# Attention transposes rotate over three PSUM banks, the value product keeps one bank, and each engine's step order in the attention pairs changes

A Trainium2 kernel in raw Bass, reviewed for correctness before it was run.

## The reference

~~~python
import jax, jax.numpy as jnp
from jax import lax
import numpy as np
D_MODEL = 1024
BATCH = 1
SEQ = 1024
DEPTH = 2
CHUNK = 64
HEAD_DIM = 64
N_MIXERS = 2
SWA_Q_HEADS = 16
SWA_KV_HEADS = 4
SWA_WINDOW = 128
SWA_WIN_CHUNKS = SWA_WINDOW // CHUNK
FOX_HEADS = 16
FOX_QBLOCK = 128
D_FF = -(-8 * D_MODEL // (3 * 256)) * 256
ROPE_THETA = 10000.0
RMS_EPS = 1e-6
NEG_INF = -1e30
N_A_LAYERS = (DEPTH + 1) // 2
N_B_LAYERS = DEPTH // 2
kernel_name = "hybrid_swa_sink_fox_trunk"
def _rmsnorm(x, g):
    xf = x.astype(jnp.float32)
    y = xf * lax.rsqrt(jnp.mean(xf * xf, axis=-1, keepdims=True) + RMS_EPS)
    return (y * g.astype(jnp.float32)).astype(x.dtype)
def _rope_tables(seq_len):
    half = HEAD_DIM // 2
    inv_freq = ROPE_THETA ** (-jnp.arange(half, dtype=jnp.float32) / half)
    ang = jnp.arange(seq_len, dtype=jnp.float32)[:, None] * inv_freq[None, :]
    return jnp.cos(ang), jnp.sin(ang)
def _rope(t, cos, sin):
    half = HEAD_DIM // 2
    tf = t.astype(jnp.float32)
    t1, t2 = tf[..., :half], tf[..., half:]
    c = cos[None, :, None, :]
    s = sin[None, :, None, :]
    return jnp.concatenate([t1 * c - t2 * s, t2 * c + t1 * s], axis=-1).astype(t.dtype)
def _chunk_band(t, n_back):
    pad = ((0, 0),) * (t.ndim - 2)
    parts = []
    for p in range(n_back, 0, -1):
        parts.append(jnp.pad(t, ((0, 0), (p, 0)) + pad)[:, :-p])
    parts.append(t)
    return jnp.concatenate(parts, axis=2)
def _swa_sink_mixer(h, w_in, sinks, w_out, cos, sin):
    B, S, _ = h.shape
    nc = S // CHUNK
    G = SWA_Q_HEADS // SWA_KV_HEADS
    n_back = SWA_WIN_CHUNKS - 1
    qkv = h @ w_in
    q, k, v = jnp.split(qkv, [SWA_Q_HEADS * HEAD_DIM, (SWA_Q_HEADS + SWA_KV_HEADS) * HEAD_DIM], axis=-1)
    q = _rope(q.reshape(B, S, SWA_Q_HEADS, HEAD_DIM), cos, sin)
    k = _rope(k.reshape(B, S, SWA_KV_HEADS, HEAD_DIM), cos, sin)
    v = v.reshape(B, S, SWA_KV_HEADS, HEAD_DIM)
    q = q.reshape(B, nc, CHUNK, SWA_KV_HEADS, G, HEAD_DIM)
    kb = _chunk_band(k.reshape(B, nc, CHUNK, SWA_KV_HEADS, HEAD_DIM), n_back)
    vb = _chunk_band(v.reshape(B, nc, CHUNK, SWA_KV_HEADS, HEAD_DIM), n_back)
    logits = jnp.einsum('bcqhgd,bckhd->bchgqk', q, kb,
                        preferred_element_type=jnp.float32) * (HEAD_DIM ** -0.5)
    back = n_back - jnp.arange(SWA_WIN_CHUNKS * CHUNK) // CHUNK
    valid = jnp.arange(nc)[:, None] >= back[None, :]
    logits = jnp.where(valid[None, :, None, None, None, :], logits, NEG_INF)
    sink = jnp.broadcast_to(sinks.astype(jnp.float32).reshape(1, 1, SWA_KV_HEADS, G, 1, 1),
                            logits.shape[:-1] + (1,))
    probs = jax.nn.softmax(jnp.concatenate([logits, sink], axis=-1), axis=-1)[..., :-1]
    o = jnp.einsum('bchgqk,bckhd->bcqhgd', probs.astype(vb.dtype), vb)
    return o.reshape(B, S, SWA_Q_HEADS * HEAD_DIM) @ w_out
def _fox_mixer(h, w_in, f_bias, w_out):
    B, S, _ = h.shape
    HD = FOX_HEADS * HEAD_DIM
    nq = S // FOX_QBLOCK
    proj = h @ w_in
    q, k, v, f_logit = jnp.split(proj, [HD, 2 * HD, 3 * HD], axis=-1)
    q = q.reshape(B, S, FOX_HEADS, HEAD_DIM)
    k = k.reshape(B, S, FOX_HEADS, HEAD_DIM)
    v = v.reshape(B, S, FOX_HEADS, HEAD_DIM)
    log_f = jax.nn.log_sigmoid(f_logit.astype(jnp.float32) + f_bias.astype(jnp.float32))
    cum = jnp.cumsum(log_f, axis=1)
    cum_k = cum.transpose(0, 2, 1)
    q_blocks = q.reshape(B, nq, FOX_QBLOCK, FOX_HEADS, HEAD_DIM).transpose(1, 0, 2, 3, 4)
    c_blocks = cum.reshape(B, nq, FOX_QBLOCK, FOX_HEADS).transpose(1, 0, 3, 2)
    k_pos = jnp.arange(S)
    scale = HEAD_DIM ** -0.5
    def block(args):
        qb, cb, i = args
        s = jnp.einsum('bqhd,bkhd->bhqk', qb, k, preferred_element_type=jnp.float32) * scale
        s = s + cb[..., None] - cum_k[:, :, None, :]
        q_pos = i * FOX_QBLOCK + jnp.arange(FOX_QBLOCK)
        s = jnp.where((k_pos[None, :] <= q_pos[:, None])[None, None], s, NEG_INF)
        p = jax.nn.softmax(s, axis=-1)
        return jnp.einsum('bhqk,bkhd->bqhd', p.astype(v.dtype), v)
    o = lax.map(block, (q_blocks, c_blocks, jnp.arange(nq)))
    o = o.transpose(1, 0, 2, 3, 4).reshape(B, S, HD)
    return o @ w_out
def _swiglu(h, w_gate_up, w_down):
    gu = h @ w_gate_up
    g, u = jnp.split(gu, 2, axis=-1)
    return (jax.nn.silu(g) * u) @ w_down
def setup_inputs(seed: int = 0) -> dict:
    key = jax.random.key(seed)
    ks = jax.random.split(key, 16)
    f32 = jnp.float32
    D = D_MODEL
    swa_in_w = (SWA_Q_HEADS + 2 * SWA_KV_HEADS) * HEAD_DIM
    fox_in_w = 3 * FOX_HEADS * HEAD_DIM + FOX_HEADS
    x = jax.random.normal(ks[0], (BATCH, SEQ, D), f32)
    norm_mix = 1.0 + 0.05 * jax.random.normal(ks[1], (DEPTH, D), f32)
    norm_ffn = 1.0 + 0.05 * jax.random.normal(ks[2], (DEPTH, D), f32)
    swa_w_in = jax.random.normal(ks[3], (N_A_LAYERS, D, swa_in_w), f32) * D ** -0.5
    swa_sinks = jax.random.normal(ks[4], (N_A_LAYERS, SWA_Q_HEADS), f32)
    swa_w_out = jax.random.normal(ks[5], (N_A_LAYERS, SWA_Q_HEADS * HEAD_DIM, D), f32) * (SWA_Q_HEADS * HEAD_DIM) ** -0.5
    fox_w_in = jax.random.normal(ks[6], (N_B_LAYERS, D, fox_in_w), f32) * D ** -0.5
    fox_f_bias = (jnp.linspace(1.0, 6.0, FOX_HEADS, dtype=f32)[None, :]
                  + 0.1 * jax.random.normal(ks[7], (N_B_LAYERS, FOX_HEADS), f32))
    fox_w_out = jax.random.normal(ks[8], (N_B_LAYERS, FOX_HEADS * HEAD_DIM, D), f32) * (FOX_HEADS * HEAD_DIM) ** -0.5
    ffn_w_gate_up = jax.random.normal(ks[9], (DEPTH, D, 2 * D_FF), f32) * D ** -0.5
    ffn_w_down = jax.random.normal(ks[10], (DEPTH, D_FF, D), f32) * D_FF ** -0.5
    norm_final = 1.0 + 0.05 * jax.random.normal(ks[11], (D,), f32)
    return {"x": x, "norm_mix": norm_mix, "norm_ffn": norm_ffn,
            "swa_w_in": swa_w_in, "swa_sinks": swa_sinks, "swa_w_out": swa_w_out,
            "fox_w_in": fox_w_in, "fox_f_bias": fox_f_bias, "fox_w_out": fox_w_out,
            "ffn_w_gate_up": ffn_w_gate_up, "ffn_w_down": ffn_w_down,
            "norm_final": norm_final}
def reference(x, norm_mix, norm_ffn, swa_w_in, swa_sinks, swa_w_out,
              fox_w_in, fox_f_bias, fox_w_out, ffn_w_gate_up, ffn_w_down, norm_final):
    cos, sin = _rope_tables(x.shape[1])
    for i in range(DEPTH):
        h = _rmsnorm(x, norm_mix[i])
        j = i // N_MIXERS
        if i % N_MIXERS == 0:
            mix = _swa_sink_mixer(h, swa_w_in[j], swa_sinks[j], swa_w_out[j], cos, sin)
        else:
            mix = _fox_mixer(h, fox_w_in[j], fox_f_bias[j], fox_w_out[j])
        x = x + mix.astype(x.dtype)
        h = _rmsnorm(x, norm_ffn[i])
        x = x + _swiglu(h, ffn_w_gate_up[i], ffn_w_down[i]).astype(x.dtype)
    return _rmsnorm(x, norm_final)
_drawn_inputs = setup_inputs
def setup_inputs(seed=0):
    import zlib
    import numpy as np
    out = dict(_drawn_inputs(seed))
    spreads = {}
    factors = {'swa_sinks': 8.0}
    for name, (base, spread) in spreads.items():
        noise = np.random.default_rng([zlib.crc32(name.encode()), seed]).standard_normal(out[name].shape)
        drawn = base * np.exp(spread * noise) if base else spread * noise
        out[name] = __import__('jax').numpy.asarray(drawn.astype(out[name].dtype))
    for name, factor in factors.items():
        out[name] = (out[name] * factor).astype(out[name].dtype)
    return out
~~~

## The kernel before

This version passed the check below.

Parts that the change does not touch are left out, as marked.

~~~python
import numpy as np
from contextlib import ExitStack
import concourse.bass as bass
from concourse import mybir
FP32 = mybir.dt.float32
F32R = mybir.dt.float32r
BF16 = mybir.dt.bfloat16
ALU = mybir.AluOpType
ACT = mybir.ActivationFunctionType
AX = mybir.AxisListType
P = 128
SEQ = 1024
D = 1024
KD = D // P
TT = SEQ // P
HALF = SEQ // 2
HD = 64
CHUNK = 64
SWA_Q, SWA_KV = 16, 4
GQ = SWA_Q // SWA_KV
FOX_H = 16
D_FF = 2816
FT = D_FF // P
FF_GROUPS = (8, 7, 7)
SWA_IN = (SWA_Q + 2 * SWA_KV) * HD // P
FOX_IN = 3 * FOX_H * HD // P
EPS = 1e-6
SCALE = HD ** -0.5
BIG = 1e30
def trunk(nc, x, norm_mix, norm_ffn, swa_w_in, swa_sinks, swa_w_out, fox_w_in, fox_f_bias, fox_w_out,
          w_gate_up, w_down, norm_final, rope, masks, out):
    ctx = ExitStack()
    with ctx:
# ... lines 34 to 105 left out
        psum = nc.alloc_psum_tensor("psum", [P, 8 * HALF], FP32)
        bank = [psum[:, i * HALF:(i + 1) * HALF] for i in range(8)]
        x_scr = nc.dram_tensor("x_scr", [P, KD, SEQ], FP32).ap()
        swa_qkv = nc.dram_tensor("swa_qkv", [SWA_IN * P, SEQ], FP32).ap()
        fox_qkv = nc.dram_tensor("fox_qkv", [FOX_IN * P, SEQ], FP32).ap()
        cum_scr = nc.dram_tensor("cum_scr", [FOX_H, SEQ], FP32).ap()
        def sem(name):
            return ctx.enter_context(nc.semaphore(name))
# ... lines 114 to 159 left out
        C_F0 = C_O0 + KD
        C_A1 = C_F0 + 2 * FT + KD * len(FF_GROUPS)
        C_O1 = C_A1 + FOX_IN
        C_F1 = C_O1 + KD
        C_END = C_F1 + 2 * FT + KD * len(FF_GROUPS)
        def wait(eng, s, value):
            if not (isinstance(value, int) and value <= 0):
                eng.wait_ge(s, value)
        def ff_phases(c0):
            c, t, found = c0, 0, []
            for n in FF_GROUPS:
                found.append((c, c + 2 * n, t, n))
                c, t = c + 2 * n + KD, t + n
            return found
        def half(h):
            return slice(h * HALF, (h + 1) * HALF)
        def apart(eng):
            eng.nop(nofuse=True)
        block = ctx.enter_context(nc.Block())
        class Attention:
            def __init__(self, name):
# ... lines 181 to 187 left out
                self.max_done = sem(f"{name}_max_done")
                self.exp_done = sem(f"{name}_exp_done")
                self.sum_done = sem(f"{name}_sum_done")
                self.inv_done = sem(f"{name}_inv_done")
                self.norm_done = sem(f"{name}_norm_done")
                self.t_done = sem(f"{name}_t_done")
                self.ph_done = sem(f"{name}_ph_done")
                self.t_free = sem(f"{name}_t_free")
                self.pv_done = sem(f"{name}_pv_done")
                self.oh_done = sem(f"{name}_oh_done")
                self.o_free = sem(f"{name}_o_free")
                self.fills = [1 if i < 4 else 2 for i in range(TT)] if self.fox else [2] * TT
                self.v_at = 4
                self.unit_fills = sum(self.fills) + 2
                self.groups = TT // 2 if self.fox else TT
            def fill(self, u, t):
                last_unit = isinstance(u, int) and u == self.units - 1
                return 2 + self.unit_fills * u + sum(self.fills[:t]) + (2 if t > self.v_at and not last_unit else 0)
            def v_fill(self, u):
                if isinstance(u, int) and u == 0:
                    return 0
                return 2 + self.unit_fills * (u - 1) + sum(self.fills[:self.v_at + 1])
        swa, fox = Attention("swa"), Attention("fox")
        cum_in = [sem(f"fox_cum_in{e}") for e in range(2)]
        swa_row = sem("swa_row")
        N_CONST = 9
        GATE_STEPS = 14
        def a_step(pi, s, last):
            if s < 2 * TT:
                return 2 * pi + s // TT, s // TT, s % TT
            return None if last else (2 * pi + 2, 0, s - 2 * TT)
        def a_done(a, pi, s, first):
            if s == 0:
                return None if first else (2 * pi - 1, 1, TT - 1, pi - 1)
            e, t = (s - 1) // TT, (s - 1) % TT
            if a.fox and t % 2 == 0:
                return None
            return 2 * pi + e, e, t, pi
        def cols(t, a, n=P):
            return t[:, a:a + n]
        def rows(e):
            return slice(e * HD, (e + 1) * HD)
        def fox_w(t):
            return (t + 1) * P
        w_in_view = {"swa": swa_w_in[0].rearrange("(k p) n -> p k n", p=P),
                     "fox": fox_w_in[0].rearrange("(k p) n -> p k n", p=P)}
# ... lines 234 to 240 left out
        def _(sp):
            def load_w(c, p, src, n=KD):
                wait(sp, w_split, c - 1)
                sp.dma_start(w_raw[p][:, 0:n, :], src).then_inc(w_loaded[p], 16)
            def strip(view, m):
                return view[:, :, bass.ds(m * P, P)]
            def load_out_w(c0, view, i):
                for p in range(2):
                    load_w(c0 + 2 * i + p, p, strip(view, 2 * i + p))
            def load_unit(a, u, e):
                if a.fox:
                    wait(sp, a.q_lo, u)
                    for r in range(2):
                        sp.dma_start(q_raw[rows(r), :], a.qkv[bass.ds(u * HD, HD), :]).then_inc(a.q_in, 16)
                else:
                    for pr in range(2):
                        wait(sp, a.q_lo, 2 * u + pr)
                        sp.dma_start(q_raw[:, :], a.qkv[bass.ds((2 * u + pr) * P, P), :]).then_inc(a.q_in, 16)
                        if pr == 0:
                            load_kv(a, u, e)
                if a.fox:
                    load_kv(a, u, e)
                    wait(sp, a.max_done, TT * (u - 1))
                    sp.dma_start(cum_all[e][:, :], cum_scr[bass.ds(u, 1), :].to_broadcast([P, SEQ])).then_inc(cum_in[e], 16)
            def load_kv(a, u, e):
                heads_q = FOX_H if a.fox else SWA_Q
                wait(sp, a.k_lo, u)
                for r in range(2):
                    sp.dma_start(k_raw[rows(r), :], a.qkv[bass.ds((heads_q + u) * HD, HD), :]).then_inc(a.k_in, 16)
                if not (isinstance(u, int) and u == 0):
                    sp.wait_ge(a.t_done, a.v_fill(u - 1) + 2)
                for r in range(2):
                    sp.dma_start(v_raw[rows(r), :], a.qkv[bass.ds((heads_q + a.units + u) * HD, HD), :]).then_inc(a.v_in, 16)
# ... lines 274 to 282 left out
            def attention_loads(a):
# ... lines 284 to 294 left out
                else:
                    for u in range(1, a.units):
                        load_unit(a, u, u % 2)
                sp.wait_ge(a.pv_done, a.groups * a.units)
                k = 2 if a.fox else 0
                sp.dma_start(x_t[:, 0:2, :], x_scr[:, 0:2, :]).then_inc(x_back[k], 16)
# ... lines 301 to 346 left out
        def _(pool):
# ... lines 348 to 373 left out
            def sum_squares(c0, k):
                def pair(i, first):
                    for p in range(2):
                        for h in range(2):
                            n = 16 * k + 4 * i + 2 * p + h
                            pool.wait_ge(sq_done, n + 1)
                            wait(pool, sq_used, n)
                            if first and p == 0:
                                nc.gpsimd.tensor_copy(ssq[:, half(h)], sq[h][:, :]).then_inc(sq_used, 1)
# ... lines 383 to 402 left out
        def _(act):
            def high(c, p):
                act.wait_ge(w_loaded[p], 8 * (c - p) + 16)
                wait(act, mm_done, 2 * c - 2)
                nc.scalar.activation(w_hi[p][:, :, :], w_raw[p][:, :, :], ACT.Copy).then_inc(w_high, 1)
            def norm_root(k):
                act.wait_ge(nat_done, k + 1)
                nc.scalar.activation(nat_y[:, :], bank[5][:, 0:TT], ACT.Sqrt, bias=eps_c[:, :], scale=1.0 / D)\
                    .then_inc(sd_done, 1)
            def norm_spread(k):
                for h in range(2):
                    act.wait_ge(bc_done, 2 * k + h + 1)
                    nc.scalar.activation(rstd[:, half(h)], bank[6 + h], ACT.Copy).then_inc(rstd_ready, 1)
            def store_strip(c, m, s, value, dst):
                act.wait_ge(s, value)
                act.dma_start(dst[bass.ds(m * P, P), :], work_c[:, :]).then_inc(qkv_stored, 16)
            def exps(a, u, e, t):
# ... lines 420 to 422 left out
                if a.fox:
                    s = score[sl][:, 0:fox_w(t)]
                    nc.scalar.activation(s, s, ACT.Exp, bias=neg_max[sl][:, 0:1], scale=-1.0,
                                         accum_out=psum_l[sl][:, 0:1]).then_inc(a.exp_done, 1)
                    return
                for g in range(GQ):
                    w0 = 0 if t else P
                    s = score[sl][:, g * 2 * P + w0:(g + 1) * 2 * P]
                    nc.scalar.activation(s, s, ACT.Exp, bias=neg_max[sl][:, g:g + 1], scale=-1.0,
                                         accum_out=psum_l[sl][:, g:g + 1])
                nc.scalar.activation(sink_e[sl][:, :], sink_e[sl][:, :], ACT.Exp).then_inc(a.exp_done, 1)
            def probs_high(a, u, e, t):
                g, par = (t // 2, t // 2 % 2) if a.fox else (t, t % 2)
                wait(act, a.pv_done, a.groups * u + g - 1)
                for j in range(a.fills[t]):
                    f = a.fill(u, t) + j
                    tb = bank[4 + (a.fill(e, t) + j) % 2]
                    act.wait_ge(a.t_done, f + 1)
                    nb = min(4, t + 1 - 4 * j)
                    if a.fox:
                        nc.scalar.activation(fox_p_hi[par][:, 4 * j:4 * j + nb, t % 2 * P:t % 2 * P + P],
                                             tb[:, 0:nb * P].rearrange("p (b q) -> p b q", q=P), ACT.Copy)\
                            .then_inc(a.ph_done, 1)
                    else:
                        nc.scalar.activation(swa_p_hi[par][:, j, :], tb, ACT.Copy).then_inc(a.ph_done, 1)
            def values_high(a, u, e):
                wait(act, a.pv_done, a.groups * (u - 1))
                for j in range(2):
                    act.wait_ge(a.t_done, a.v_fill(u) + j + 1)
                    nc.scalar.activation(v_hi[e][:, 4 * j:4 * j + 4, :],
                                         bank[4 + (a.v_fill(e) + j) % 2].rearrange("p (b q) -> p b q", q=P),
                                         ACT.Copy).then_inc(a.ph_done, 1)
            def query_high(a, u, e, pr=0):
                if a.fox:
                    act.wait_ge(a.q_in, 32 * (u + 1))
                    dst = fox_q_hi[e][:, :]
                else:
                    act.wait_ge(a.q_in, 16 * (2 * u + pr + 1))
                    dst = swa_q_hi[e][:, pr, :]
                wait(act, a.qk_done, TT * (u - 1))
                nc.scalar.activation(dst, q_raw[:, :], ACT.Copy, scale=-1.0).then_inc(a.q_hi, 1)
            def key_high(a, u, e):
                act.wait_ge(a.k_in, 32 * (u + 1))
                wait(act, a.qk_done, TT * (u - 1))
                dst = fox_k[e] if a.fox else swa_k_hi[e]
                nc.scalar.activation(dst[:, :], k_raw[:, :], ACT.Copy).then_inc(a.k_hi, 1)
            def result_high(a, u, e, t, pi):
                g = t // 2 if a.fox else t
                pb = bank[6 + g % 2]
                act.wait_ge(a.pv_done, a.groups * u + g + 1)
                if a.fox:
                    apart(act)
                    nc.scalar.activation(o_hi[rows(e), bass.ds(pi, 1), 2 * P * g:2 * P * (g + 1)],
                                         pb[rows(e), 0:2 * P].unsqueeze(1), ACT.Copy).then_inc(a.oh_done, 1)
                else:
                    for r in range(2):
                        last = nc.scalar.activation(
                            o_hi[rows(r), 2 * u:2 * u + 2, t * P:(t + 1) * P],
                            pb.rearrange("p (a b q) -> p a b q", a=2, b=2)[rows(r), :, r, :], ACT.Copy)
                    last.then_inc(a.oh_done, 1)
            def pair_act(a, pi, first, last):
                for s in range(2 * TT):
                    u, e, t = a_step(pi, s, last)
                    if ahead := a_step(pi, s + 2, last):
                        exps(a, *ahead)
                    probs_high(a, u, e, t)
                    if nxt := a_step(pi, (s // TT + 1) * TT, last):
                        if t == 0:
                            query_high(a, nxt[0], nxt[1])
                        if t == 1:
                            key_high(a, nxt[0], nxt[1])
                        if t == 2 and not a.fox:
                            query_high(a, nxt[0], nxt[1], 1)
                        if t == a.v_at:
                            values_high(a, nxt[0], nxt[1])
                    if done := a_done(a, pi, s, first):
                        result_high(a, *done)
                if last:
                    result_high(a, 2 * pi + 1, 1, TT - 1, pi)
            def attention(a):
                query_high(a, 0, 0)
# ... lines 504 to 514 left out
            def update(c0, k, store=False, final=False):
                def pair(i, ahead=True):
                    for p in range(2):
                        c = c0 + 2 * i + p
                        m = 2 * i + p
                        for h in range(2):
# ... lines 521 to 525 left out
                            nc.scalar.activation(dst, xs, ACT.Copy, scale=gains[:, k + 1, bass.ds(m, 1)])\
                                .then_inc(hi_done, 1)
                            wait(act, sq_used, n - 1)
                            apart(act)
                            nc.scalar.activation(sq[h][:, :].unsqueeze(1), xs, ACT.Square).then_inc(sq_done, 1)
# ... lines 531 to 542 left out
            def ffn(layer, c0, k):
                for gi, (cg, cd, t0, n) in enumerate(ff_phases(c0)):
# ... lines 545 to 563 left out
                    else:
                        with act.Fori(0, n) as j:
                            pair(j)
                    if gi < len(FF_GROUPS) - 1:
                        with act.Fori(0, KD // 2) as i:
                            for p in range(2):
# ... lines 570 to 577 left out
            for t in range(TT):
# ... lines 579 to 581 left out
                act.wait_ge(start_copy, 2 * t + 1)
                wait(act, start_sum, t)
                nc.scalar.activation(start_sq[:, :, :], x_t[:, :, t * P:(t + 1) * P], ACT.Square)\
                    .then_inc(start_copy, 1)
# ... lines 586 to 638 left out
        def _(dve):
            V = nc.vector
# ... lines 641 to 649 left out
            def norm_factor(k):
                dve.wait_ge(sd_done, k + 1)
                step(V.tensor_scalar(nat_v[:, :], bank[5][:, 0:TT], 1.0 / D, EPS, ALU.mult, ALU.add))
                step(V.reciprocal(nat_y[:, :], nat_y[:, :]))
                step(V.tensor_tensor(nat_t[:, :], nat_y[:, :], nat_y[:, :], ALU.mult))
# ... lines 655 to 664 left out
            def scores(a, u, e, t):
# ... lines 666 to 669 left out
                if a.fox:
# ... lines 671 to 674 left out
                    V.tensor_tensor_reduce(out=score[sl][:, 0:w], in0=ps[:, 0:w], in1=cum_all[e][:, 0:w],
                                           scale=SCALE, scalar=3.0e38, op0=ALU.add, op1=ALU.min,
                                           accum_out=neg_max[sl][:, 0:1]).then_inc(a.max_done, 1)
                    return
                if t == 0:
                    V.memset(score[sl][:, :].rearrange("p (g w) -> p g w", g=GQ)[:, :, 0:P], 0.0)
                w0 = 0 if t else P
                for g in range(GQ):
                    at0 = g % 2 * HALF + g // 2 * 2 * P
                    V.tensor_tensor_reduce(out=score[sl][:, g * 2 * P + w0:(g + 1) * 2 * P],
                                           in0=ps[:, at0 + w0:at0 + 2 * P],
                                           in1=band[:, :, :].rearrange("p a b -> p (a b)")[:, w0:2 * P],
                                           scale=SCALE, scalar=sinks[:, GQ * u + g:GQ * u + g + 1],
# ... lines 688 to 692 left out
            def inverse(a, u, e, t):
                n = TT * u + t
                sl = (TT * e + t) % 4
                dve.wait_ge(a.exp_done, n + 1)
                if a.fox:
                    V.reciprocal(inv_l[sl][:, 0:1], psum_l[sl][:, 0:1]).then_inc(a.inv_done, 1)
                else:
                    V.tensor_tensor(psum_l[sl][:, :], psum_l[sl][:, :], sink_e[sl][:, :], ALU.add)\
                        .then_inc(a.sum_done, 1)
                    dve.wait_ge(a.sum_done, n + 1)
                    V.reciprocal(inv_l[sl][:, :], psum_l[sl][:, :]).then_inc(a.inv_done, 1)
            def probs_low(a, u, e, t):
                par = t // 2 % 2 if a.fox else t % 2
                for j in range(a.fills[t]):
                    f = a.fill(u, t) + j
                    tb = bank[4 + (a.fill(e, t) + j) % 2]
                    dve.wait_ge(a.ph_done, f + 1)
                    nb = min(4, t + 1 - 4 * j)
                    if a.fox:
                        at0 = (slice(None), slice(4 * j, 4 * j + nb), slice(t % 2 * P, t % 2 * P + P))
                        V.tensor_tensor(fox_p_lo[par][at0], tb[:, 0:nb * P].rearrange("p (b q) -> p b q", q=P),
                                        fox_p_hi[par][at0].bitcast(FP32), ALU.subtract).then_inc(a.t_free, 1)
                    else:
                        V.tensor_tensor(swa_p_lo[par][:, j, :], tb, swa_p_hi[par][:, j, :].bitcast(FP32),
                                        ALU.subtract).then_inc(a.t_free, 1)
            def values_low(a, u, e):
                for j in range(2):
                    dve.wait_ge(a.ph_done, a.v_fill(u) + j + 1)
                    at0 = (slice(None), slice(4 * j, 4 * j + 4), slice(None))
                    V.tensor_tensor(v_lo[e][at0], bank[4 + (a.v_fill(e) + j) % 2].rearrange("p (b q) -> p b q", q=P),
                                    v_hi[e][at0].bitcast(FP32), ALU.subtract).then_inc(a.t_free, 1)
            def query_low(a, u, e, pr=0):
                if a.fox:
                    dve.wait_ge(a.q_hi, u + 1)
                    hi, lo = fox_q_hi[e][:, :], fox_q_lo[e][:, :]
                else:
                    dve.wait_ge(a.q_hi, 2 * u + pr + 1)
                    hi, lo = swa_q_hi[e][:, pr, :], swa_q_lo[e][:, pr, :]
                V.scalar_tensor_tensor(out=lo, in0=q_raw[:, :], scalar=-1.0, in1=hi.bitcast(FP32),
                                       op0=ALU.mult, op1=ALU.subtract).then_inc(a.q_lo, 1)
            def key_low(a, u, e):
                dve.wait_ge(a.k_hi, u + 1)
                if a.fox:
                    k = fox_k[e][rows(1), :]
                    V.tensor_tensor(k, k_raw[rows(1), :], k.bitcast(FP32), ALU.subtract).then_inc(a.k_lo, 1)
                else:
                    V.tensor_tensor(swa_k_lo[e][:, :], k_raw[:, :], swa_k_hi[e][:, :].bitcast(FP32), ALU.subtract)\
                        .then_inc(a.k_lo, 1)
            def result_low(a, u, e, t, pi):
                g = t // 2 if a.fox else t
                pb = bank[6 + g % 2]
                dve.wait_ge(a.oh_done, a.groups * u + g + 1)
                if a.fox:
                    at0 = (rows(e), bass.ds(pi, 1), slice(2 * P * g, 2 * P * (g + 1)))
                    V.tensor_tensor(o_lo[at0], pb[rows(e), 0:2 * P].unsqueeze(1), o_hi[at0].bitcast(FP32),
                                    ALU.subtract).then_inc(a.o_free, 1)
                else:
                    for r in range(2):
                        at0 = (rows(r), slice(2 * u, 2 * u + 2), slice(t * P, (t + 1) * P))
                        last = V.tensor_tensor(o_lo[at0],
                                               pb.rearrange("p (a b q) -> p a b q", a=2, b=2)[rows(r), :, r, :],
                                               o_hi[at0].bitcast(FP32), ALU.subtract)
                    last.then_inc(a.o_free, 1)
            def pair_dve(a, pi, first, last):
                for s in range(2 * TT):
                    u, e, t = a_step(pi, s, last)
                    if ahead := a_step(pi, s + 3, last):
                        scores(a, *ahead)
                    if ahead := a_step(pi, s + 2, last):
                        inverse(a, *ahead)
                    probs_low(a, u, e, t)
                    if nxt := a_step(pi, (s // TT + 1) * TT, last):
                        if t == 0:
                            query_low(a, nxt[0], nxt[1])
                        if t == 1:
                            key_low(a, nxt[0], nxt[1])
                        if t == 2 and not a.fox:
                            query_low(a, nxt[0], nxt[1], 1)
                        if t == a.v_at:
                            values_low(a, nxt[0], nxt[1])
                    if done := a_done(a, pi, s, first):
                        result_low(a, *done)
                if last:
                    result_low(a, 2 * pi + 1, 1, TT - 1, pi)
            def attention(a):
                query_low(a, 0, 0)
# ... lines 779 to 791 left out
                pair_dve(a, a.units // 2 - 1, False, True)
            def update(c0, k, back=None, ahead_last=True, final=False, plain=False):
                def pair(i, ahead=True, back_sem=None):
                    if back_sem is not None:
                        dve.wait_ge(back_sem, 16)
                    for p in range(2):
                        c = c0 + 2 * i + p
                        m = 2 * i + p
                        for h in range(2):
                            dve.wait_ge(mm_done, 2 * c + h + 1)
                            xs = x_t[:, bass.ds(m, 1), half(h)]
                            V.tensor_tensor(xs, bank[2 * p + h].unsqueeze(1), xs, ALU.add).then_inc(evac_done, 1)
                        if not (plain or final):
                            for h in range(2):
# ... lines 806 to 812 left out
                        if ahead:
                            low(c + 2, p)
                pair(0, back_sem=x_back[back] if back is not None else None)
                if back is not None:
                    dve.wait_ge(x_back[back + 1], 16)
                if final:
# ... lines 819 to 824 left out
            def ffn(layer, c0, k):
                for gi, (cg, cd, t0, n) in enumerate(ff_phases(c0)):
                    def pair(j):
                        tile = FT * layer + t0 + j
                        c = cg + 2 * j
                        if not (isinstance(tile, int) and tile == 0):
                            dve.wait_ge(prod_done, 2 * tile)
                        for h in range(2):
                            scale_half(c, h, work_a, bank[h])
                        low(c + 2, 0)
                        if not (isinstance(tile, int) and tile == 0):
                            dve.wait_ge(hid_ready, 2 * tile)
                        for h in range(2):
                            scale_half(c + 1, h, work_b, bank[2 + h])
                        for h in range(2):
                            dve.wait_ge(silu_done, 2 * tile + h + 1)
# ... lines 841 to 863 left out
            V.tensor_copy(causal_bf[:, :], causal[:, :]).then_inc(const_ready, 1)
            V.tensor_scalar(sinks[:, :], sinks[:, :], -1.0, None, ALU.mult).then_inc(const_ready, 1)
            for t in range(TT):
                wc = work_c[:, :].rearrange("p (k q) -> p k q", q=P)
                dve.wait_ge(start_copy, 2 * t + 1)
                wait(dve, h_ready, t)
                V.tensor_tensor(wc, x_t[:, :, t * P:(t + 1) * P], gains[:, 0, :].unsqueeze(2).to_broadcast([P, KD, P]), ALU.mult)\
                    .then_inc(start_gain, 1)
# ... lines 872 to 922 left out
            G = [g[:, :] for g in gate]
# ... lines 924 to 962 left out
        def _(pe):
            T = nc.tensor
            def chunk(c, p, n, mh, ml, ready=None, after=None):
                pe.wait_ge(w_split, c + 1)
                for h in range(2):
                    wait(pe, evac_done, 2 * c + h - 3)
                    for k in range(n):
                        if ready:
                            ready(h, k)
                        T.matmul(bank[2 * p + h], w_hi[p][:, k, :], mh[:, k, half(h)], start=k == 0, stop=False)
                        T.matmul(bank[2 * p + h], w_hi[p][:, k, :], ml[:, k, half(h)], start=False, stop=False)
                        last = T.matmul(bank[2 * p + h], w_lo[p][:, k, :], mh[:, k, half(h)], start=False,
                                        stop=k == n - 1)
                    last.then_inc(mm_done, 1)
                    if after:
                        after(h)
            def norm_sums(k):
# ... lines 980 to 984 left out
                for t in range(TT):
                    last = T.matmul(bank[5][:, t:t + 1], ssq[:, t * P:(t + 1) * P], ones[:, 0:1], start=True, stop=True)
                last.then_inc(nat_done, 1)
            def norm_bc(k):
                pe.wait_ge(diag_done, k_diag(k) + 1)
                for h in range(2):
                    T.matmul(bank[6 + h], ones[:, :], diag[:, 4 * h:4 * h + 4, :], start=True, stop=True)\
                        .then_inc(bc_done, 1)
            def k_diag(k):
                return k
            def linear(c0, pairs, n, mh, ml, ready=None, norm=None):
                def after0(h):
                    if norm is not None and h == 0:
                        norm_sums(norm)
                def after1(h):
                    if norm is not None and h == 0:
                        norm_bc(norm)
                chunk(c0, 0, n, mh, ml, ready, after0)
                chunk(c0 + 1, 1, n, mh, ml, None, after1)
            def linear_rest(c0, pairs, n, mh, ml, first=1):
                with pe.Fori(first, pairs) as i:
                    for p in range(2):
                        chunk(c0 + 2 * i + p, p, n, mh, ml)
            def h_wait(base):
                def ready(h, k):
                    pe.wait_ge(h_ready, base + 2 * k + h + 1)
                return ready
            def qk(a, u, e, t):
                n = TT * u + t
                slot = t % 2
                wait(pe, a.max_done, n - 1)
                if t == 0:
                    pe.wait_ge(a.q_lo, u + 1 if a.fox else 2 * u + 2)
                    pe.wait_ge(a.k_lo, u + 1)
                qs = slice(t * P, (t + 1) * P)
                if a.fox:
                    w = fox_w(t)
                    for cc in range(0, w, HALF):
                        ww = min(HALF, w - cc)
                        ps = bank[2 * slot + cc // HALF][:, 0:ww]
                        diagonal = cc + ww == w
                        T.matmul(ps, fox_q_hi[e][:, qs], fox_k[e][:, cc:cc + ww], start=True, stop=False)
# ... lines 1027 to 1030 left out
                else:
                    k0 = (t - 1) * P if t else 0
                    w0 = 0 if t else P
                    for pr in range(2):
                        for n3, (qq, kk) in enumerate(((swa_q_hi, swa_k_hi), (swa_q_hi, swa_k_lo),
                                                       (swa_q_lo, swa_k_hi))):
                            for r in range(2):
                                last = T.matmul(bank[2 * slot + r][:, pr * 2 * P + w0:(pr + 1) * 2 * P],
                                                qq[e][rows(r), pr, qs], kk[e][rows(r), k0:(t + 1) * P],
                                                start=n3 == 0, stop=n3 == 2)
                last.then_inc(a.qk_done, 1)
            def transposes(a, u, e, t):
                n = TT * u + t
                sl = (TT * e + t) % 4
                pe.wait_ge(a.norm_done, n + 1)
                for j in range(a.fills[t]):
                    f = a.fill(u, t) + j
                    tb = bank[4 + (a.fill(e, t) + j) % 2]
                    wait(pe, a.t_free, f - 1)
                    nb = min(4, t + 1 - 4 * j) if a.fox else GQ
                    for b in range(nb):
                        at0 = (4 * j + b) * P if a.fox else b * 2 * P + j * P
                        last = T.transpose(tb[:, b * P:(b + 1) * P], score[sl][:, at0:at0 + P], ident[:, :])
                    last.then_inc(a.t_done, 1)
            def v_transposes(a, u, e):
                pe.wait_ge(a.v_in, 32 * (u + 1))
                for j in range(2):
                    f = a.v_fill(u) + j
                    tb = bank[4 + (a.v_fill(e) + j) % 2]
                    wait(pe, a.t_free, f - 1)
                    for b in range(4):
                        last = T.transpose(tb[:, b * P:(b + 1) * P], cols(v_raw, (4 * j + b) * P), ident[:, :])
                    last.then_inc(a.t_done, 1)
            def pv(a, u, e, t, pi):
                g, par = (t // 2, t // 2 % 2) if a.fox else (t, t % 2)
                pb = bank[6 + g % 2]
                pe.wait_ge(a.t_free, a.fill(u, t) + a.fills[t])
                wait(pe, a.o_free, a.groups * u + g - 1)
                if a.fox:
                    terms = [(k, k, slice(0 if k < t else P, 2 * P)) for k in range(t + 1)]
                    ph, pl = fox_p_hi[par], fox_p_lo[par]
                else:
                    terms = [(t - 1 + j, j, slice(0, HALF)) for j in range(0 if t else 1, 2)]
                    ph, pl = swa_p_hi[par], swa_p_lo[par]
                for i, (vt, pt, cs) in enumerate(terms):
                    T.matmul(pb[:, cs], v_hi[e][:, vt, :], ph[:, pt, cs], start=i == 0, stop=False)
                    T.matmul(pb[:, cs], v_hi[e][:, vt, :], pl[:, pt, cs], start=False, stop=False)
                    last = T.matmul(pb[:, cs], v_lo[e][:, vt, :], ph[:, pt, cs], start=False, stop=i == len(terms) - 1)
                last.then_inc(a.pv_done, 1)
            def pair_pe(a, pi, first, last):
                for s in range(2 * TT):
                    u, e, t = a_step(pi, s, last)
                    if ahead := a_step(pi, s + 3, last):
                        qk(a, *ahead)
                    transposes(a, u, e, t)
                    if t == a.v_at:
                        if nxt := a_step(pi, (s // TT + 1) * TT, last):
                            v_transposes(a, nxt[0], nxt[1])
                    if done := a_done(a, pi, s, first):
                        pv(a, *done)
                if last:
                    pv(a, 2 * pi + 1, 1, TT - 1, pi)
            def attention(a):
                pe.wait_ge(evac_done, 2 * (C_O1 if a.fox else C_O0))
                pe.wait_ge(rstd_ready, 6 if a.fox else 2)
                v_transposes(a, 0, 0)
                qk(a, 0, 0, 0)
                qk(a, 0, 0, 1)
                qk(a, 0, 0, 2)
                pair_pe(a, 0, True, False)
# ... lines 1101 to 1104 left out
            def out_projection(a, c0):
                pe.wait_ge(a.o_free, a.groups * a.units)
                linear(c0, KD // 2, KD, o_hi, o_lo)
                linear_rest(c0, KD // 2, KD, o_hi, o_lo)
# ... lines 1109 to 1120 left out
            for t in range(TT):
# ... lines 1122 to 1124 left out
                for k in range(KD):
                    at0 = t % 2 * D + k * P
                    last = T.transpose(psum[:, at0:at0 + P], start_x[t % 2][:, k * P:(k + 1) * P], ident[:, :])
                last.then_inc(xin_t, 1)
            pe.wait_ge(start_copy, 2 * TT - 1)
# ... lines 1130 to 1139 left out
            for h in range(2):
                for k in range(KD):
                    dst = bank[4 + h][0:FOX_H, :]
                    T.matmul(dst, wf_hi[:, k, :], h_hi[:, k, half(h)], start=k == 0, stop=False)
                    T.matmul(dst, wf_hi[:, k, :], h_lo[:, k, half(h)], start=False, stop=False)
# ... lines 1145 to 1153 left out
            for t in range(TT):
                if t >= 2:
                    pe.wait_ge(out_ready, t - 1)
                for k in range(KD):
                    at0 = t % 2 * D + k * P
                    last = T.transpose(psum[:, at0:at0 + P], x_fin[:, k, t * P:(t + 1) * P], ident[:, :])
                last.then_inc(out_t, 1)
_INS = ["x", "norm_mix", "norm_ffn", "swa_w_in", "swa_sinks", "swa_w_out", "fox_w_in", "fox_f_bias", "fox_w_out",
# ... lines 1162 to 1174 left out
def kernel(**inputs):
# ... lines 1176 to 1180 left out
    for name in _INS:
        a = np.ascontiguousarray(inputs[name])
        arrays[f"in_{name}"] = a
        args[name] = nc.dram_tensor(f"in_{name}", a.shape, mybir.dt.from_np(a.dtype), kind="ExternalInput").ap()
    for name, a in (("rope", rope), ("masks", masks)):
        arrays[f"in_{name}"] = a
        args[name] = nc.dram_tensor(f"in_{name}", a.shape, FP32, kind="ExternalInput").ap()
    out = nc.dram_tensor("out_0", (1, SEQ, D), FP32, kind="ExternalOutput").ap()
# ... lines 1189 to 1194 left out
~~~

## The change

The change gives the probability and value transposes three PSUM banks (4, 5, 7) instead of two, so TensorE can run further ahead of the ScalarE and VectorE evacuations. The value product, which previously alternated between banks 6 and 7, is left with bank 6. A per-mixer table `turns`, one period of two units long, gives each fill its bank, and `bank_of` also returns how many fills ago that bank was last used, so the `t_free` wait can be exact. Each engine now does the current step's transposes or evacuations before the look-ahead `qk`, `scores`, `inverse` and `exps`.

~~~diff
--- before.py
+++ after.py
@@ -199,15 +199,27 @@
                 self.fills = [1 if i < 4 else 2 for i in range(TT)] if self.fox else [2] * TT
                 self.v_at = 4
                 self.unit_fills = sum(self.fills) + 2
                 self.groups = TT // 2 if self.fox else TT
+                n = 2 * self.unit_fills
+                self.turns = [T_BANKS[i % 3] for i in range(n)]
+                if n % 3 == 1:
+                    self.turns[-1] = T_BANKS[1]
             def fill(self, u, t):
                 last_unit = isinstance(u, int) and u == self.units - 1
                 return 2 + self.unit_fills * u + sum(self.fills[:t]) + (2 if t > self.v_at and not last_unit else 0)
             def v_fill(self, u):
                 if isinstance(u, int) and u == 0:
                     return 0
                 return 2 + self.unit_fills * (u - 1) + sum(self.fills[:self.v_at + 1])
+            def bank_of(self, u, e, t, j):
+                known = u if isinstance(u, int) else e
+                f = (self.v_fill(known) if t is None else self.fill(known, t)) + j - 2
+                n = len(self.turns)
+                ago = next(d for d in range(1, n) if self.turns[(f - d) % n] == self.turns[f % n])
+                return bank[self.turns[f % n]], ago
+        T_BANKS = (4, 5, 7)
+        O_BANK = 6
         swa, fox = Attention("swa"), Attention("fox")
         cum_in = [sem(f"fox_cum_in{e}") for e in range(2)]
         swa_row = sem("swa_row")
         N_CONST = 9
@@ -435,9 +447,9 @@
                 g, par = (t // 2, t // 2 % 2) if a.fox else (t, t % 2)
                 wait(act, a.pv_done, a.groups * u + g - 1)
                 for j in range(a.fills[t]):
                     f = a.fill(u, t) + j
-                    tb = bank[4 + (a.fill(e, t) + j) % 2]
+                    tb = a.bank_of(u, e, t, j)[0]
                     act.wait_ge(a.t_done, f + 1)
                     nb = min(4, t + 1 - 4 * j)
                     if a.fox:
                         nc.scalar.activation(fox_p_hi[par][:, 4 * j:4 * j + nb, t % 2 * P:t % 2 * P + P],
@@ -449,9 +461,9 @@
                 wait(act, a.pv_done, a.groups * (u - 1))
                 for j in range(2):
                     act.wait_ge(a.t_done, a.v_fill(u) + j + 1)
                     nc.scalar.activation(v_hi[e][:, 4 * j:4 * j + 4, :],
-                                         bank[4 + (a.v_fill(e) + j) % 2].rearrange("p (b q) -> p b q", q=P),
+                                         a.bank_of(u, e, None, j)[0].rearrange("p (b q) -> p b q", q=P),
                                          ACT.Copy).then_inc(a.ph_done, 1)
             def query_high(a, u, e, pr=0):
                 if a.fox:
                     act.wait_ge(a.q_in, 32 * (u + 1))
@@ -467,9 +479,9 @@
                 dst = fox_k[e] if a.fox else swa_k_hi[e]
                 nc.scalar.activation(dst[:, :], k_raw[:, :], ACT.Copy).then_inc(a.k_hi, 1)
             def result_high(a, u, e, t, pi):
                 g = t // 2 if a.fox else t
-                pb = bank[6 + g % 2]
+                pb = bank[O_BANK]
                 act.wait_ge(a.pv_done, a.groups * u + g + 1)
                 if a.fox:
                     apart(act)
                     nc.scalar.activation(o_hi[rows(e), bass.ds(pi, 1), 2 * P * g:2 * P * (g + 1)],
@@ -482,11 +494,11 @@
                     last.then_inc(a.oh_done, 1)
             def pair_act(a, pi, first, last):
                 for s in range(2 * TT):
                     u, e, t = a_step(pi, s, last)
+                    probs_high(a, u, e, t)
                     if ahead := a_step(pi, s + 2, last):
                         exps(a, *ahead)
-                    probs_high(a, u, e, t)
                     if nxt := a_step(pi, (s // TT + 1) * TT, last):
                         if t == 0:
                             query_high(a, nxt[0], nxt[1])
                         if t == 1:
@@ -704,9 +716,9 @@
             def probs_low(a, u, e, t):
                 par = t // 2 % 2 if a.fox else t % 2
                 for j in range(a.fills[t]):
                     f = a.fill(u, t) + j
-                    tb = bank[4 + (a.fill(e, t) + j) % 2]
+                    tb = a.bank_of(u, e, t, j)[0]
                     dve.wait_ge(a.ph_done, f + 1)
                     nb = min(4, t + 1 - 4 * j)
                     if a.fox:
                         at0 = (slice(None), slice(4 * j, 4 * j + nb), slice(t % 2 * P, t % 2 * P + P))
@@ -718,9 +730,9 @@
             def values_low(a, u, e):
                 for j in range(2):
                     dve.wait_ge(a.ph_done, a.v_fill(u) + j + 1)
                     at0 = (slice(None), slice(4 * j, 4 * j + 4), slice(None))
-                    V.tensor_tensor(v_lo[e][at0], bank[4 + (a.v_fill(e) + j) % 2].rearrange("p (b q) -> p b q", q=P),
+                    V.tensor_tensor(v_lo[e][at0], a.bank_of(u, e, None, j)[0].rearrange("p (b q) -> p b q", q=P),
                                     v_hi[e][at0].bitcast(FP32), ALU.subtract).then_inc(a.t_free, 1)
             def query_low(a, u, e, pr=0):
                 if a.fox:
                     dve.wait_ge(a.q_hi, u + 1)
@@ -739,9 +751,9 @@
                     V.tensor_tensor(swa_k_lo[e][:, :], k_raw[:, :], swa_k_hi[e][:, :].bitcast(FP32), ALU.subtract)\
                         .then_inc(a.k_lo, 1)
             def result_low(a, u, e, t, pi):
                 g = t // 2 if a.fox else t
-                pb = bank[6 + g % 2]
+                pb = bank[O_BANK]
                 dve.wait_ge(a.oh_done, a.groups * u + g + 1)
                 if a.fox:
                     at0 = (rows(e), bass.ds(pi, 1), slice(2 * P * g, 2 * P * (g + 1)))
                     V.tensor_tensor(o_lo[at0], pb[rows(e), 0:2 * P].unsqueeze(1), o_hi[at0].bitcast(FP32),
@@ -755,13 +767,13 @@
                     last.then_inc(a.o_free, 1)
             def pair_dve(a, pi, first, last):
                 for s in range(2 * TT):
                     u, e, t = a_step(pi, s, last)
+                    probs_low(a, u, e, t)
                     if ahead := a_step(pi, s + 3, last):
                         scores(a, *ahead)
                     if ahead := a_step(pi, s + 2, last):
                         inverse(a, *ahead)
-                    probs_low(a, u, e, t)
                     if nxt := a_step(pi, (s // TT + 1) * TT, last):
                         if t == 0:
                             query_low(a, nxt[0], nxt[1])
                         if t == 1:
@@ -1044,10 +1056,10 @@
                 sl = (TT * e + t) % 4
                 pe.wait_ge(a.norm_done, n + 1)
                 for j in range(a.fills[t]):
                     f = a.fill(u, t) + j
-                    tb = bank[4 + (a.fill(e, t) + j) % 2]
-                    wait(pe, a.t_free, f - 1)
+                    tb, ago = a.bank_of(u, e, t, j)
+                    wait(pe, a.t_free, f - ago + 1)
                     nb = min(4, t + 1 - 4 * j) if a.fox else GQ
                     for b in range(nb):
                         at0 = (4 * j + b) * P if a.fox else b * 2 * P + j * P
                         last = T.transpose(tb[:, b * P:(b + 1) * P], score[sl][:, at0:at0 + P], ident[:, :])
@@ -1055,18 +1067,18 @@
             def v_transposes(a, u, e):
                 pe.wait_ge(a.v_in, 32 * (u + 1))
                 for j in range(2):
                     f = a.v_fill(u) + j
-                    tb = bank[4 + (a.v_fill(e) + j) % 2]
-                    wait(pe, a.t_free, f - 1)
+                    tb, ago = a.bank_of(u, e, None, j)
+                    wait(pe, a.t_free, f - ago + 1)
                     for b in range(4):
                         last = T.transpose(tb[:, b * P:(b + 1) * P], cols(v_raw, (4 * j + b) * P), ident[:, :])
                     last.then_inc(a.t_done, 1)
             def pv(a, u, e, t, pi):
                 g, par = (t // 2, t // 2 % 2) if a.fox else (t, t % 2)
-                pb = bank[6 + g % 2]
+                pb = bank[O_BANK]
                 pe.wait_ge(a.t_free, a.fill(u, t) + a.fills[t])
-                wait(pe, a.o_free, a.groups * u + g - 1)
+                wait(pe, a.o_free, a.groups * u + g)
                 if a.fox:
                     terms = [(k, k, slice(0 if k < t else P, 2 * P)) for k in range(t + 1)]
                     ph, pl = fox_p_hi[par], fox_p_lo[par]
                 else:
@@ -1079,11 +1091,11 @@
                 last.then_inc(a.pv_done, 1)
             def pair_pe(a, pi, first, last):
                 for s in range(2 * TT):
                     u, e, t = a_step(pi, s, last)
+                    transposes(a, u, e, t)
                     if ahead := a_step(pi, s + 3, last):
                         qk(a, *ahead)
-                    transposes(a, u, e, t)
                     if t == a.v_at:
                         if nxt := a_step(pi, (s // TT + 1) * TT, last):
                             v_transposes(a, nxt[0], nxt[1])
                     if done := a_done(a, pi, s, first):
~~~

## The check

The check is the build for the chip, then a run in the instruction-level simulator with its race detector on. The run must end, and the outputs must be finite and agree with the reference within bounds. The ways it can end:

A. it passes
B. a data race: two accesses to the same memory (SBUF, PSUM or DRAM) that nothing orders, a PSUM bank conflict among them
C. a semaphore race: a wait that different increments can meet, or an increment or clear that is not ordered with a wait and can change what the wait sees
D. deadlock or hang: instructions wait on each other for ever, whether the build finds the cycle, the simulator stops, or the run times out
E. NaN or inf turns up in an output or on the way
F. wrong values: finite, but they differ from the reference by more than the check allows
G. a read of memory that was never written or still holds another tile's data, or an access out of bounds
H. the build refuses the kernel: no space, an operand or instruction that the hardware rules do not allow, or a check of the builder such as low-precision accumulation
I. the chip stops the program with an error

## The review, before the run

**Fill numbering.** For fox, `fills` is 1,1,1,1,2,2,2,2, so `unit_fills` is 14 and the table has 28 entries. Since 28 % 3 is 1, `self.turns[-1] = T_BANKS[1]` makes entry 27 bank 5, not 4. For swa the table has 36 entries and needs no patch.

Within a fox pair, counting from `fill - 2`, the even unit owns 0–13 and the odd unit 14–27. In the odd unit, t=4 is 18 and 19, the next unit's value fills are 20 and 21, and t=5 is 22 and 23. By the table, 19 is bank 5, 20 is bank 7, 21 is bank 4 and 22 is bank 5.

**Symbolic units (least trusted place).** `bank_of` replaces a non-integer `u` by `e`. For `fill` this is sound, because the period is two units. For `v_fill` it is not: `if isinstance(u, int) and u == 0: return 0` is a special case for the prologue.

The fox middle pairs have every mark of a hardware loop: `bass.ds(pi, 1)`, `bass.ds(u * HD, HD)` and the `isinstance` tests. There, `a_step` yields `(2 * pi + 2, 0, 0)` for the next unit. `known` becomes 0, so `f` is -2 and -1, and the table gives entries 26 and 27: banks 7 and 5, with `ago` 3 and 2. The true entries are 20 and 21: banks 7 and 4. The old code tolerated the special case because only the parity of `v_fill` mattered, and it was even both ways.

All three engines call `bank_of` with the same arguments, so they agree that the second value fill lives in bank 5. Its own wait, with `ago` 2, covers fill 19 and is enough. The next fill is not covered. Fill 22 (`transposes` at t=5) is bank 5 with `ago` 3, so `wait(pe, a.t_free, f - ago + 1)` only asks that fill 19 be free. Fill 21 may still be unread in the same bank.

**Other edges that could order fill 22 after fill 21's readers:**
- `pv` at that step waits for t=3 fills (through 17) and for an earlier `o_free`.
- `norm_done` for t=5 follows `inverse`, which VectorE issued one step before `values_low`.
- `qk` comes after the transposes.

None waits for `values_high` or `values_low`. TensorE may therefore write bank 5 while ScalarE or VectorE reads the value transpose. By the Trainium skill's page "PSUM — Partial Sum Buffer", such a cross-engine overlap in one bank and quadrant is a collision, and the chip does not arbitrate it. The values could also come out wrong, but the race detector should speak first. Pair 0 and the last pair use integer `u`, so the first bad trip is pi=1.

**Checked and found safe:**
- swa is unrolled with integer `u`; its period 36 divides by 3, and every reuse distance is 3.
- Fox wrap: entry 0 (bank 4) looks back 4, entry 1 (bank 5) looks back 2 to entry 27, and entry 2 (bank 7) looks back 4. These match real use.
- First use of bank 7: `pe.wait_ge(rstd_ready, 6 if a.fox else 2)` follows ScalarE's read of the norm broadcast in that bank.
- Bank 6: `wait(pe, a.o_free, a.groups * u + g)` requires every earlier result to be read by VectorE, which itself follows ScalarE through `oh_done`.
- Deadlock: `transposes(s)` needs `norm_done(s)`, fed by `exps` and `inverse` issued at step s-2. `qk(s+3)` needs scores from step s-2. `pv` needs a result evacuated at an earlier step. No cycle appears in the new orders.
- Score slots: look-ahead distances are unchanged, and moving evacuations earlier removes no visible wait.
- `T_BANKS` and `O_BANK` are bound before `Attention(...)` is called.
- Dtypes, shapes and numerics are untouched.

Chances: A 4%, B 86%, C 1%, D 3%, E 1%, F 4%, G 0.5%, H 0.3%, I 0.2%.

Forecast: B

## The result

The version failed with a data race.

~~~text
PsumBankConflict: PSUM bank conflict (core 0): Activation READ(psum) and the earlier PE WRITE(psum) both use PSUM bank 5, partitions 0-31, and nothing orders them: the earlier instruction is PE instruction #6767 and engine Activation is only synchronized with PE instructions through #6751. Two engines may not access one 2048-byte PSUM bank within the same 32-partition quadrant at the same time, reads included and whether or not their bytes overlap (here partitions 0-127 on PE and 0-127 on Activation): the bank is one single-ported RAM per partition and the hardware does not arbitrate. On trn2 the NEFF runs to completion and NRT reports TRAINIUM_NC_ERROR_TYPE_PSUM_COLLISION (NRT_EXEC_COMPLETED_WITH_ERR, code 1004), a colliding read can return corrupted data and a colliding Activation or DVE write is mostly dropped; measured for every pairing of a PE write, an Activation read or write and a DVE read or write in one block, clean across quadrants and across banks. Order the two with a semaphore wait, or put them on different banks. (neuron-cc's scheduler fences such pairs, in a pass concourse does not run; Tile serializes the accesses to each PSUM bank.)
Prior Instruction I-10723 :  PE Matmult out=[dt.float32@psum_set+2944:[[4096, 128], [1, 128]]] in=[dt.float32@ident_121_set:[[128, 128], [1, 128]], dt.float32@score1_62_set+384:[[1024, 128], [1, 128]]] start_tensor_calc=True stop_tensor_calc=True is_transpose=True tile_size=(128, 128) tile_position=(0, 0)  update:S[fox_t_done]++1
Current Instruction I-2999 : ACT Activation wait:S[fox_t_done]>=R[Activation_tmp_2996] out=[dt.float32r@v_hi0_68_set+512:[[1024, 128], [1, 512]]] in=[dt.float32@psum_set+2560:[[4096, 128], [1, 512]], 0, 1, 0] func=ActivationFunctionType.Copy  update:S[fox_ph_done]++1
~~~

## The repair

A later version passed the same check. Against the failing version:

~~~diff
--- before.py
+++ after.py
@@ -206,19 +206,19 @@
                     self.turns[-1] = T_BANKS[1]
             def fill(self, u, t):
                 last_unit = isinstance(u, int) and u == self.units - 1
                 return 2 + self.unit_fills * u + sum(self.fills[:t]) + (2 if t > self.v_at and not last_unit else 0)
             def v_fill(self, u):
                 if isinstance(u, int) and u == 0:
                     return 0
                 return 2 + self.unit_fills * (u - 1) + sum(self.fills[:self.v_at + 1])
             def bank_of(self, u, e, t, j):
-                known = u if isinstance(u, int) else e
+                known = u if isinstance(u, int) else 2 + e if t is not None or e else 4
                 f = (self.v_fill(known) if t is None else self.fill(known, t)) + j - 2
                 n = len(self.turns)
                 ago = next(d for d in range(1, n) if self.turns[(f - d) % n] == self.turns[f % n])
                 return bank[self.turns[f % n]], ago
         T_BANKS = (4, 5, 7)
         O_BANK = 6
         swa, fox = Attention("swa"), Attention("fox")
         cum_in = [sem(f"fox_cum_in{e}") for e in range(2)]
         swa_row = sem("swa_row")
~~~

## Why

**The lines.** `bank_of` needs the position of a fill inside the 28-entry fox table. For a symbolic unit it takes that position from `known = u if isinstance(u, int) else e`. When `t is None` it then calls `self.v_fill(known)`, and `v_fill` begins with `if isinstance(u, int) and u == 0:` and `return 0`. That zero belongs to the prologue fills made before unit 0. A symbolic even unit in the pair loop becomes the integer 0 and falls into this case.

**The arithmetic.** For fox, `unit_fills` is 14 and the fills of t=0 to 4 add up to 6. Value fills made during an odd unit should be `v_fill(2) - 2 = 20` and 21, which are banks 7 and 4. The code computes `0 + j - 2`, that is -2 and -1, or entries 26 and 27. Those are banks 7 and 5, with `ago` 3 and 2.

The first value fill gets the right bank by luck. The second goes to bank 5, and its own wait is sufficient because entry 19 was the last user of that bank.

The next fill is entry 22, t=5, j=0, also bank 5. Its `ago` is 3, so `wait(pe, a.t_free, f - ago + 1)` asks only that entry 19 be free. Nothing makes it wait until the value fill in bank 5 has been read.

**The message.** Each bank holds 512 fp32 columns.
- The read at `psum_set+2560` is the start of bank 5. Its output `v_hi0` at +512 is `values_high` with e=0, j=1.
- The write at `psum_set+2944` is bank 5, block 3. Its input `score1` at +384 is slot 1, block 3, so t=5, j=0. At t=1 only two blocks are transposed.
- ScalarE is synchronized through PE #6751. If that is the last value transpose, `pv` for t=3 adds 4 terms of 3 matmuls and t=5 adds 4 transposes, which reaches #6767. The count fits when waits are not numbered.
- The wait value sits in a register, so the unit was symbolic.

In PE code order, `v_transposes` and `pv` come before the t=5 `transposes`. ScalarE's `t_done` wait orders its read after the value transposes. No edge orders the later write after that read.

**The repair.** One line changes: `known = u if isinstance(u, int) else 2 + e if t is not None or e else 4`. For value fills with e=0, `v_fill(4)` is 50, so `f` is 48 and 49, or 20 and 21 modulo 28. The second value fill moves to bank 4. Its next user, entry 24, looks back 3 to entry 21. Entry 22 looks back to entry 19, the true last user of bank 5.

This is a cure: the table and the waits now describe the real sequence. For the other symbolic cases, 2 + e gives the same positions as e did, so that part of the line changes no bank. `2 + e` alone would also give 20 and 21 for e=0 (not run).

The single `O_BANK`, the third transpose bank and the new step orders all remain in the passing version, so none of them is the fault by itself.

**Not settled.** The loop lines are left out, and the message does not say in which trip the conflict arose. Whether values would also have differed was not reached.

## On a chip

Yes, if the overlap happens in time. By the Trainium skill's page "PSUM — Partial Sum Buffer", a TensorE write against a ScalarE read in one bank and quadrant is not arbitrated, raises a collision error with status 1004, and can return wrong data to the reader. By the code, a write landing before the read would also replace the value transpose with probabilities; no chip run is shown.

## The review in hindsight

The forecast was right and named the cause. The deciding step was to evaluate `bank_of` for a symbolic unit with numbers: "`known` becomes 0, so `f` is -2 and -1, and the table gives entries 26 and 27", set against the true entries 20 and 21. It then checked the next user of bank 5, entry 22, and listed the other edges that might have ordered it. The message agrees: the write is the t=5 transpose in bank 5 and the reader is `values_high` for e=0, j=1.

The remark that the old code needed only the parity of `v_fill` explains why the same special case was harmless before.

One statement went further than the evidence: "so the first bad trip is pi=1". The loop lines are left out, and the message gives a register, not a trip.

## What to carry to other kernels

When a rotation changes from two buffers to a longer period, recheck every place that stands a small constant in for a loop variable. A substitute that was right modulo 2 may be wrong modulo the new period, above all where the index function has a special case for its first value. Compute the true and the substituted index for each parity, and check that each later user's wait covers the last actual user of its bank. Engines that agree on a wrong bank do not disagree visibly; here the gap showed at the next fill of that bank.
